# A change to a kernel

A Trainium2 kernel in Tile for eight cores. Each change is traced through the code before it is run; then its result is given, and at the end why.

## The reference

~~~python
import math
import jax, jax.numpy as jnp
from jax import lax
import numpy as np
D_MODEL = 1024
BATCH = 1
SEQ = 512
DEPTH = 2
N_MIXERS = 2
N_CONV = (DEPTH + 1) // 2
N_ATTN = DEPTH // 2
CONV_WIDTH = 31
N_HEADS = 16
HEAD_DIM = D_MODEL // N_HEADS
BLOCK_Q = 128
PEER_HEADS = 8
PEER_DQ = 256
PEER_DQH = PEER_DQ // 2
N_KEYS = 128
N_EXPERTS = N_KEYS * N_KEYS
PEER_TOPK = 16
PEER_CHUNK = 128
ADA_CHUNKS = 6
EPS = 1e-6
kernel_name = 'hybrid_conv_stickbreak_peer_adaln'
def _rmsnorm(x, g):
    x32 = x.astype(jnp.float32)
    y = x32 * lax.rsqrt(jnp.mean(x32 * x32, axis=-1, keepdims=True) + EPS)
    return y.astype(x.dtype) * g
def _layernorm(x, g, b):
    x32 = x.astype(jnp.float32)
    mu = jnp.mean(x32, axis=-1, keepdims=True)
    var = jnp.mean(jnp.square(x32 - mu), axis=-1, keepdims=True)
    y = (x32 - mu) * lax.rsqrt(var + EPS)
    return y.astype(x.dtype) * g + b
def _conformer_conv(h, w_in, b_in, w_dw, b_dw, ln_g, ln_b, w_out, b_out):
    a, gate = jnp.split(h @ w_in + b_in, 2, axis=-1)
    u = a * jax.nn.sigmoid(gate)
    u = lax.conv_general_dilated(
        u, w_dw[:, None, :], window_strides=(1,),
        padding=[(CONV_WIDTH - 1, 0)],
        dimension_numbers=('NWC', 'WIO', 'NWC'),
        feature_group_count=D_MODEL) + b_dw
    u = jax.nn.silu(_layernorm(u, ln_g, ln_b))
    return u @ w_out + b_out
def _stick_breaking_attention(h, w_qkv, w_o):
    B, S, _ = h.shape
    qkv = (h @ w_qkv).reshape(B, S, 3, N_HEADS, HEAD_DIM)
    q = jnp.transpose(qkv[:, :, 0], (0, 2, 1, 3))
    k = jnp.transpose(qkv[:, :, 1], (0, 2, 1, 3))
    v = jnp.transpose(qkv[:, :, 2], (0, 2, 1, 3))
    scale = 1.0 / math.sqrt(HEAD_DIM)
    outs = []
    for blk in range(S // BLOCK_Q):
        q0 = blk * BLOCK_Q
        kend = q0 + BLOCK_Q
        qb = q[:, :, q0:kend]
        kb = k[:, :, :kend]
        vb = v[:, :, :kend]
        z = jnp.einsum('bhqd,bhkd->bhqk', qb, kb).astype(jnp.float32) * scale
        t_idx = q0 + jnp.arange(BLOCK_Q)[:, None]
        s_idx = jnp.arange(kend)[None, :]
        mask = s_idx < t_idx
        log_beta = jax.nn.log_sigmoid(z)
        log_1m = jnp.where(mask, -jax.nn.softplus(z), 0.0)
        log_w = log_beta + lax.cumsum(log_1m, axis=3, reverse=True) - log_1m
        a = jnp.where(mask, jnp.exp(log_w), 0.0).astype(vb.dtype)
        outs.append(jnp.einsum('bhqk,bhkd->bhqd', a, vb))
    o = jnp.concatenate(outs, axis=2)
    o = jnp.transpose(o, (0, 2, 1, 3)).reshape(B, S, N_HEADS * HEAD_DIM)
    return o @ w_o
def _peer(h, w_q, sub_keys, u_tab, v_tab):
    B, S, D = h.shape
    T = B * S
    hf = h.reshape(T, D)
    q = (hf @ w_q).reshape(T, PEER_HEADS, 2, PEER_DQH)
    s = jnp.einsum('thcd,hcnd->thcn', q, sub_keys).astype(jnp.float32)
    top_s, top_i = lax.top_k(s, PEER_TOPK)
    cand = (top_s[:, :, 0, :, None] + top_s[:, :, 1, None, :]).reshape(
        T, PEER_HEADS, PEER_TOPK * PEER_TOPK)
    best_s, best_c = lax.top_k(cand, PEER_TOPK)
    i1 = jnp.take_along_axis(top_i[:, :, 0], best_c // PEER_TOPK, axis=-1)
    i2 = jnp.take_along_axis(top_i[:, :, 1], best_c % PEER_TOPK, axis=-1)
    experts = i1 * N_KEYS + i2
    gates = jax.nn.softmax(best_s, axis=-1).astype(h.dtype)
    n_chunk = T // PEER_CHUNK
    hk = PEER_HEADS * PEER_TOPK
    xs = hf.reshape(n_chunk, PEER_CHUNK, D)
    es = experts.reshape(n_chunk, PEER_CHUNK, hk)
    gs = gates.reshape(n_chunk, PEER_CHUNK, hk)
    def chunk(args):
        xc, ec, gc = args
        u_sel = u_tab[ec]
        act = jax.nn.gelu(jnp.einsum('tkd,td->tk', u_sel, xc), approximate=False) * gc
        return jnp.einsum('tk,tkd->td', act, v_tab[ec])
    y = lax.map(chunk, (xs, es, gs))
    return y.reshape(B, S, D)
def setup_float32(seed: int = 0) -> dict:
    key = jax.random.key(0)
    ks = jax.random.split(key, 24)
    D = D_MODEL
    n = jax.random.normal
    f = jnp.float32
    inv = D ** -0.5
    return {
        'x': n(ks[0], (BATCH, SEQ, D), f),
        'c': n(ks[1], (BATCH, D), f),
        'ada_w': n(ks[2], (DEPTH, D, ADA_CHUNKS * D), f) * (0.5 * inv),
        'ada_b': n(ks[3], (DEPTH, ADA_CHUNKS * D), f) * 0.01,
        'norm_mix_g': 1.0 + 0.02 * n(ks[4], (DEPTH, D), f),
        'norm_ffn_g': 1.0 + 0.02 * n(ks[5], (DEPTH, D), f),
        'cv_w_in': n(ks[6], (N_CONV, D, 2 * D), f) * inv,
        'cv_b_in': n(ks[7], (N_CONV, 2 * D), f) * 0.01,
        'cv_w_dw': n(ks[8], (N_CONV, CONV_WIDTH, D), f) * CONV_WIDTH ** -0.5,
        'cv_b_dw': n(ks[9], (N_CONV, D), f) * 0.01,
        'cv_ln_g': 1.0 + 0.02 * n(ks[10], (N_CONV, D), f),
        'cv_ln_b': n(ks[11], (N_CONV, D), f) * 0.01,
        'cv_w_out': n(ks[12], (N_CONV, D, D), f) * inv,
        'cv_b_out': n(ks[13], (N_CONV, D), f) * 0.01,
        'sb_w_qkv': n(ks[14], (N_ATTN, D, 3 * N_HEADS * HEAD_DIM), f) * inv,
        'sb_w_o': n(ks[15], (N_ATTN, N_HEADS * HEAD_DIM, D), f) * (N_HEADS * HEAD_DIM) ** -0.5,
        'pk_w_q': n(ks[16], (DEPTH, D, PEER_HEADS * PEER_DQ), f) * inv,
        'pk_keys': n(ks[17], (DEPTH, PEER_HEADS, 2, N_KEYS, PEER_DQH), f) * PEER_DQH ** -0.5,
        'pk_u': n(ks[18], (DEPTH, N_EXPERTS, D), f) * inv,
        'pk_v': n(ks[19], (DEPTH, N_EXPERTS, D), f),
        'final_g': 1.0 + 0.02 * n(ks[20], (D,), f),
    }
def reference_float32(x, c, ada_w, ada_b, norm_mix_g, norm_ffn_g, cv_w_in, cv_b_in, cv_w_dw,
              cv_b_dw, cv_ln_g, cv_ln_b, cv_w_out, cv_b_out, sb_w_qkv, sb_w_o,
              pk_w_q, pk_keys, pk_u, pk_v, final_g):
    c_act = jax.nn.silu(c)
    for i in range(DEPTH):
        mod = (c_act @ ada_w[i] + ada_b[i])[:, None, :]
        sh1, sc1, g1, sh2, sc2, g2 = jnp.split(mod, ADA_CHUNKS, axis=-1)
        h = _rmsnorm(x, norm_mix_g[i]) * (1.0 + sc1) + sh1
        j = i // N_MIXERS
        if i % N_MIXERS == 0:
            m = _conformer_conv(h, cv_w_in[j], cv_b_in[j], cv_w_dw[j], cv_b_dw[j],
                                cv_ln_g[j], cv_ln_b[j], cv_w_out[j], cv_b_out[j])
        else:
            m = _stick_breaking_attention(h, sb_w_qkv[j], sb_w_o[j])
        x = x + g1 * m
        h = _rmsnorm(x, norm_ffn_g[i]) * (1.0 + sc2) + sh2
        x = x + g2 * _peer(h, pk_w_q[i], pk_keys[i], pk_u[i], pk_v[i])
    return _rmsnorm(x, final_g)
_drawn_inputs = setup_float32
def setup_float32(seed=0):
    import zlib
    import numpy as np
    out = dict(_drawn_inputs(seed))
    spreads = {}
    factors = {'norm_mix_g': 2.736,
     'cv_b_in': 4.221,
     'cv_b_dw': 3.205,
     'cv_ln_g': 2.922,
     'cv_ln_b': 4.126,
     'cv_b_out': 3.014,
     'final_g': 2.939}
    for name, (base, spread) in spreads.items():
        noise = np.random.default_rng([zlib.crc32(name.encode()), seed]).standard_normal(out[name].shape)
        drawn = base * np.exp(spread * noise) if base else spread * noise
        out[name] = __import__('jax').numpy.asarray(drawn.astype(out[name].dtype))
    for name, factor in factors.items():
        out[name] = (out[name] * factor).astype(out[name].dtype)
    return out
def setup_inputs():
    return {k: jnp.asarray(v).astype(jnp.bfloat16) for k, v in setup_float32(0).items()}
def reference(**inputs):
    out = reference_float32(**{k: v.astype(jnp.float32) for k, v in inputs.items()})
    return jax.tree.map(lambda v: v.astype(jnp.bfloat16), out)
~~~

## The kernel

This version passes the check below. Parts that the changes do not touch are left out, as marked.

~~~python
from concourse import mybir
import concourse.bass as bass
BF = mybir.dt.bfloat16
F16 = mybir.dt.float16
F32 = mybir.dt.float32
I32 = mybir.dt.int32
ALU = mybir.AluOpType
ACTF = mybir.ActivationFunctionType
AX = mybir.AxisListType
ET = mybir.EngineType
S8 = ("core_a", "core_b", "hbm")
GROUPS = [list(range(8))]
# ... lines 13 to 15 left out
def input_shard_spec():
    return {
# ... lines 18 to 23 left out
        "pk_u": (None, S8, None),
        "pk_v": (None, S8, None),
    }
def kernel(tc, ins, outs):
    nc = tc.nc
    out = outs[0]
    V, A, P, T, SP = nc.vector, nc.scalar, nc.gpsimd, nc.tensor, nc.sync
    pid = SP.partition_id()
    with (
        tc.sbuf_pool(name="c", bufs=1) as cp,
        tc.sbuf_pool(name="big", bufs=1) as big,
        tc.psum_pool(name="psum", bufs=8) as pp,
    ):
        def psum(dt=F32, n=None):
            return pp.tile([128, n or (512 if dt == F32 else 1024)], dt, name="ps", tag="ps")
        def exchange(dst, src, **kw):
            with tc.collective(replica_groups=GROUPS, shared_outs=[dst], sems=1) as cc:
                inc = cc.remote_dma_broadcast_einops(dst, src, remote_sem=cc.sems[0], **kw)
                cc.wait_inc(cc.sems[0], inc, acquire=[dst], expected_ns=2500)
        def reduce_exchange(dst, src, pattern):
            with tc.collective(replica_groups=GROUPS, shared_ins=[src], shared_outs=[dst], sems=1) as cc:
                inc = cc.remote_dma_broadcast_einops(dst, src, remote_sem=cc.sems[0], reduce=pattern, op=ALU.add)
                cc.wait_inc(cc.sems[0], inc, acquire=[dst], acquire_for_writing=[src], expected_ns=2500)
# ... lines 47 to 49 left out
        def load(out_, in_, depth=2):
            i = SP.dma_start(out=out_, in_=in_)
            if len(flight) >= depth:
                tc.add_manual_dep(i.ins, flight[-depth].ins.name, SYNC, reason="bound the loads in flight")
            flight.append(i)
            return i
        vgm = big.tile([16, 128], BF, name="vgm", offset=65536)
        vgf = big.tile([16, 128], BF, name="vgf", offset=65792)
        vr = cp.tile([34, 128], BF, name="vr")
        vw = cp.tile([32, 128], BF, name="vw")
        cT = cp.tile([128, 1], BF, name="cT")
        def rows(ap):
            return ap.rearrange("(r q) -> r q", q=128)
        A.dma_start(out=cT[:], in_=ins["c"][0, :].rearrange("(p o) -> p o", o=1))
        csig = cp.tile([128, 1], F32, name="csig")
        adab = cp.tile([96, 128], BF, name="adab")
        V.memset(csig[:], 0.0)
        with tc.manual_schedule(engines={ET.Activation}):
            A.activation(csig[:], csig[:], ACTF.Sigmoid)
            A.dma_start(out=adab[:], in_=ins["ada_b"].rearrange("l (r q) -> (l r) q", q=128))
            A.dma_start(out=vgm[:], in_=ins["norm_mix_g"].rearrange("l (r q) -> (l r) q", q=128))
            A.activation(csig[:], cT[:], ACTF.Sigmoid)
            A.dma_start(out=vw[0:31, :], in_=ins["cv_w_dw"][0])
            A.dma_start(out=vw[31:32, :], in_=ins["cv_b_dw"][0:1, :])
            A.dma_start(out=vgf[:], in_=ins["norm_ffn_g"].rearrange("l (r q) -> (l r) q", q=128))
        ada = [big.tile([128, 6144], BF, name=f"ada{l}", offset=81920 + 12288 * l) for l in range(2)]
        def load_ada(l, *parts):
            for i in parts:
                load(ada[l][:, 1024 * i:1024 * i + 1024], ins["ada_w"][l, :, 1024 * i:1024 * i + 1024], depth=3)
        xt = [cp.tile([128, 2, 1024], BF, name=f"xt{h}", tag="ob", bufs=2) for h in range(2)]
        win = big.tile([128, 8, 256], BF, name="win", offset=24576)
        winm = big.tile([128, 8, 256], F16, name="winm", offset=61440)
        xs = [big.tile([32, 1024], BF, name=f"xs{h}", offset=28672 + 2048 * h) for h in range(2)]
        def load_x(h):
            for i in range(2):
                load(xt[h][:, i, :], ins["x"][0, 256 * h + 128 * i:256 * h + 128 * i + 128, :], depth=3)
        load_ada(0, 0, 1)
        load_x(0)
        for g in (1, 0):
            for k in (0, 4):
                load(win[:, k:k + 4, 128 * g:128 * g + 128], ins["cv_w_in"][0, 128 * k:128 * k + 512, bass.ds(pid * 128 + 1024 * g, 128)].rearrange("(k p) f -> p k f", p=128), depth=3)
            if g == 1:
                SP.dma_start(out=vr[32:34, :], in_=ins["cv_b_in"][0].rearrange("(g q) -> g q", q=1024)[:, bass.ds(pid * 128, 128)])
                for (r0, v) in ((0, ins["cv_ln_g"][0, :]), (8, ins["cv_ln_b"][0, :]), (16, ins["cv_b_out"][0, :]), (24, ins["final_g"][:])):
                    SP.dma_start(out=vr[r0:r0 + 8, :], in_=rows(v))
        P.memset(winm[:, 0, 0:1], 0.0)
        load_x(1)
        load_ada(0, 2, 3, 4, 5)
        wo, wq, kn, nat, vt, UT = {}, {}, {}, {}, {}, {}
        RA, RB = 0, 32768
        def load_wo(m, src):
            wo[m] = big.tile([128, 8, 1024], BF, name=f"wo{m}", offset=65536)
            for k in range(8):
                load(wo[m][:, k, :], src[128 * k:128 * k + 128, :], depth=2 if m else 3)
        def load_routing(l):
            wq[l] = cp.tile([128, 8, 256], BF, name="wq")
            for k in (0, 4):
                load(wq[l][:, k:k + 4, :], ins["pk_w_q"][l, 128 * k:128 * k + 512, :].rearrange("(k p) f -> p k f", p=128), depth=2 if l else 3)
            kn[l] = cp.tile([128, 2, 128], BF, name="kn")
            SP.dma_start(out=kn[l][:], in_=ins["pk_keys"][l, 0].rearrange("c n d -> n c d"))
# ... lines 110 to 116 stand in the diff
                load(vt[l, a][:], ins["pk_v"][l, 128 * a:128 * a + 128, :])
        for h in range(2):
            SP.dma_start(out=xs[h][:], in_=ins["x"][0, bass.ds(pid * 32 + 256 * h, 32), :])
        load_u(0, 0)
        load_wo(0, ins["cv_w_out"][0])
        load_u(0, 1, 2, 3, 4)
        load_routing(0)
        load_u(0, *range(5, 9))
        onesf = cp.tile([128, 128], F32, name="onesf")
        P.memset(onesf[:], 1.0)
        id16 = cp.tile([128, 128], F16, name="id16")
        P.affine_select(out=id16[:], in_=onesf[:], pattern=[[-1, 128]], compare_op=ALU.is_equal, fill=0.0, base=0, channel_multiplier=1)
        idb = cp.tile([128, 128], BF, name="idb")
        V.tensor_copy(idb[:], id16[:])
        mean16 = cp.tile([128, 128], F16, name="mean16")
        V.memset(mean16[:], 1.0 / 1024.0)
        meanb = cp.tile([128, 128], BF, name="meanb")
        V.memset(meanb[:], 1.0 / 1024.0)
        epsc = cp.tile([128, 1], F32, name="epsc")
        P.memset(epsc[:], -0.5)
        u = cp.tile([128, 544], F16, name="u")
        V.memset(u[:, 0:32], 0.0)
        ca = cp.tile([128, 1], F16, name="ca")
        va = cp.tile([128, 128], F32, name="va")
        vc = cp.tile([128, 34], F32, name="vc")
        vwc = cp.tile([128, 32], F32, name="vwc")
        gmix = [va[:, 8 * l:8 * l + 8] for l in range(2)]
        gffn = [va[:, 16 + 8 * l:24 + 8 * l] for l in range(2)]
        lng, lnb, bout, fing = vc[:, 0:8], vc[:, 8:16], vc[:, 16:24], vc[:, 24:32]
        bin0, bin1, wdw, bdw = vc[:, 32:33], vc[:, 33:34], vwc[:, 0:31], vwc[:, 31:32]
        SH = [128, 8, 32]
        def flat(ap):
            return ap.rearrange("p a b -> p (a b)")
        def rsqrt(y, v, n):
            t = cp.tile([128, n], F32, name=f"nt{n}", tag=f"nt{n}", bufs=2)
            w = cp.tile([128, n], F32, name=f"nw{n}", tag=f"nw{n}", bufs=2)
            V.tensor_scalar(out=y.bitcast(I32), in0=v.bitcast(I32), scalar1=-0.5, scalar2=1597463007.0, op0=ALU.mult, op1=ALU.add)
            V.tensor_tensor(out=t[:], in0=y, in1=y, op=ALU.mult)
            V.tensor_scalar(out=y, in0=y, scalar1=0.37480021, scalar2=None, op0=ALU.mult)
            V.tensor_tensor(out=t[:], in0=t[:], in1=v, op=ALU.mult)
            V.scalar_tensor_tensor(out=w[:], in0=t[:], scalar=-3.337006270686025, in1=t[:], op0=ALU.add, op1=ALU.mult)
            V.scalar_tensor_tensor(out=y, in0=w[:], scalar=5.005098142192727, in1=y, op0=ALU.add, op1=ALU.mult)
        M = [None, None]
        msums = {}
        def mod_sums(l, j0, j1, i0=None, i1=None):
            i0, i1 = (j0, j1) if i0 is None else (i0, i1)
            pm = psum()
            if (l, j0) not in msums:
                msums[l, j0] = cp.tile([128, 8 * (j1 - j0)], F32, name=f"ms{l}{j0}")
            for b in range(8 * i0, 8 * i1):
                T.matmul(pm[:, b:b + 1], ada[l][:, 128 * b:128 * b + 128], ca[:], start=b == 8 * i0, stop=True, skip_group_check=True)
            A.copy(msums[l, j0][:, 8 * (i0 - j0):8 * (i1 - j0)], pm[:, 8 * i0:8 * i1])
        def mod_send(l, j0, j1):
            mg = cp.tile([128, 8, 8 * (j1 - j0)], F32, name=f"mg{l}{j0}", tag="mg")
            exchange(mg[:], msums[l, j0][:], repeat="R p j -> S p R j")
            msums[l, j0] = mg
        def mod_use(l, j0, j1):
            mg = msums[l, j0]
            if j0 == 0:
                M[l] = cp.tile([128, 6, 8], F32, name=f"m{l}")
            m = M[l][:, j0:j1, :]
            V.tensor_reduce(out=flat(m), in_=mg[:].rearrange("p r j -> p j r"), axis=AX.X, op=ALU.add)
            V.tensor_tensor(out=flat(m), in0=flat(m), in1=va[:, 32 + 48 * l + 8 * j0:32 + 48 * l + 8 * j1], op=ALU.add)
            for (j, g) in ((1, gmix[l]), (4, gffn[l])):
                if j0 <= j < j1:
                    V.scalar_tensor_tensor(out=M[l][:, j, :], in0=M[l][:, j, :], scalar=1.0, in1=g, op0=ALU.add, op1=ALU.mult)
        def mod(l, name):
            return M[l][:, ("b1", "a1", "g1", "b2", "a2", "g2").index(name), :]
        kT = {}
        def transpose_keys(l):
            kT[l] = cp.tile([128, 2, 128], BF, name="kT")
            ps = psum(BF)
            for c in range(2):
                T.transpose(ps[:, 128 * c:128 * c + 128], kn[l][:, c, :], idb[:])
            V.tensor_copy(flat(kT[l][:]), ps[:, 0:256])
        def transpose_u(l, *tiles):
            for a in tiles:
                UT[l, a] = big.tile([128, 1024], BF, name=f"UT{l}{a}", offset=(RB if l else RA) + 2048 * a)
                ps = psum(BF)
                for c in range(8):
                    T.transpose(ps[:, 128 * c:128 * c + 128], nat[l, a][:, 128 * c:128 * c + 128], idb[:])
                eng = V.tensor_copy if a in ((0, 11, 13, 15) if l else (4, 6, 8)) else A.copy
                eng(UT[l, a][:], ps[:])
        def rstd_of(h, sqb, eng=None):
            pv = psum()
            for k in range(8):
                T.matmul(pv[:, 0:32], meanb[:], sqb[:, k, :], start=k == 0, stop=k == 7)
            ve = cp.tile([128, 32], F32, name=f"ve{h}")
            V.tensor_scalar(out=ve[:], in0=pv[:, 0:32], scalar1=EPS, scalar2=None, op0=ALU.add)
            rs = cp.tile([128, 32], F32, name=f"rs{h}")
            if eng is P:
                P.tensor_tensor(out=rs[:], in0=ve[:], in1=epsc[:].to_broadcast([128, 32]), op=ALU.pow)
            else:
                rsqrt(rs[:], ve[:], 32)
            return rs
        xres = [cp.tile(SH, F32, name=f"xres{h}") for h in range(2)]
        sqx = [cp.tile(SH, BF, name=f"sqx{h}") for h in range(2)]
        xa = [cp.tile(SH, F32, name=f"xa{h}") for h in range(2)]
        hall = [None, None]
        def residual(h, pz, g, j0, j1, square=None):
            n = j1 - j0
            d = cp.tile([128, 8, 32], F32, name=f"dres{h}")
            V.tensor_tensor(out=d[:, j0:j1, :], in0=pz[:, 0:32 * n].rearrange("p (a b) -> p a b", b=32), in1=bc(g[:, j0:j1], [128, n, 32], 2), op=ALU.mult)
            V.tensor_tensor(out=xres[h][:, j0:j1, :], in0=xres[h][:, j0:j1, :], in1=d[:, j0:j1, :], op=ALU.add)
            if square is A:
                A.activation(flat(sqx[h][:, j0:j1, :]), flat(xres[h][:, j0:j1, :]), ACTF.Square)
            else:
                V.tensor_tensor(out=sqx[h][:, j0:j1, :], in0=xres[h][:, j0:j1, :], in1=xres[h][:, j0:j1, :], op=ALU.mult)
        def project_residual(h, src, w, g1, square=None):
            pj = psum()
            for j in range(8):
                for k in range(8):
                    T.matmul(pj[:, 32 * j:32 * j + 32], w[:, k, 128 * j:128 * j + 128], src[:, k, :], start=k == 0, stop=k == 7)
            residual(h, pj, g1, 0, 8, square)
        def normed_gather(h, a, b, mid=None, eng=None):
            V.tensor_tensor(out=xa[h][:], in0=xres[h][:], in1=bc(a, SH, 2), op=ALU.mult)
            if mid:
                mid()
            r = rstd_of(h, sqx[h], eng)
            V.tensor_tensor(out=xa[h][:], in0=xa[h][:], in1=bc(r[:], SH, 1), op=ALU.mult)
            hm = cp.tile(SH, F16, name=f"hm{h}")
            V.tensor_tensor(out=hm[:], in0=xa[h][:], in1=bc(b, SH, 2), op=ALU.add)
            t = cp.tile([128, 8, 256], F16, name=f"hall{h}")
            exchange(t[:], flat(hm[:]), repeat="R p f -> S p R f")
# ... lines 241 to 244 left out
        fr = [cp.tile([128, 7, 128], F32, name=f"fr{h}", tag="oa", bufs=2) for h in range(2)]
        bb = cp.tile([128, 2], F32, name="bb")
        b1h = cp.tile([128, 8], F16, name="b1h")
        xT = [big.tile([128, 8, 256], BF, name=f"xT{h}", offset=16384 + 4096 * h) for h in range(2)]
        diag = big.tile([128, 31, 128], BF, name="diag", offset=106496)
# ... lines 250 to 256 left out
        def conv_norm(h, tiles=(0, 1)):
            junk = [cp.tile([128, 1024], F16, name="junk", tag="gs", bufs=2) for _ in range(2)]
# ... lines 259 to 273 left out
        def conv_transpose(h, mid=None):
            for i, eng in ((0, A.copy if h else V.tensor_copy), (1, A.copy if h else V.tensor_copy)):
                ps = psum(BF)
# ... lines 277 to 334 left out
        def conv_residual_in(h):
            ps = psum(BF)
# ... lines 337 to 460 left out
        def onehots(l, h):
            gate, i1v, i2v = RT[h][:, 0:32], RT[h][:, 32:64], RT[h][:, 64:96]
            i1i = cp.tile([128, 2, 32], I32, name="i1i")
            ob = [cp.tile([128, 128, 16], F16, name="ob", tag="ob", bufs=2) for _ in range(2)]
            shp = [128, 128, 16]
            V.tensor_copy(i1i[:, 0, :], i1v)
            V.tensor_tensor(out=ob[0][:], in0=iotan[:], in1=bc(i2v[:, 0:16], shp, 1), op=ALU.is_equal)
# ... lines 468 to 477 left out
            for p in range(2):
                if p:
                    V.tensor_tensor(out=ob[p][:], in0=iotan[:], in1=bc(i2v[:, 16:32], shp, 1), op=ALU.is_equal)
                oa = cp.tile(shp, F16, name="oa", tag="oa", bufs=2)
                s4 = [128, 16, 8, 16]
                V.tensor_tensor(
                    out=oa[:].rearrange("p (h l) t -> p h l t", l=8),
                    in0=bc(ohi[:, :, 16 * p:16 * p + 16], s4, 2), in1=bc(olo[:, :, 16 * p:16 * p + 16], s4, 1), op=ALU.mult)
                onehot[h, p] = (ob[p], oa)
        def gates(l, h, p):
            ob, oa = onehot[h, p]
            gs = cp.tile([128, 8, 16, 16], F16, name="gs", tag="gs", bufs=2)
            gsv = gs[:].rearrange("p r i t -> p (r i) t")
            for q4 in range(4):
                pgm = psum()
                for tt in range(4):
                    t = 4 * q4 + tt
                    T.matmul(pgm[:, 128 * tt:128 * tt + 128], ob[:, :, t], oa[:, :, t], start=True, stop=True)
                A.copy(gsv[:, :, 4 * q4:4 * q4 + 4], pgm[:].rearrange("p (t i) -> p i t", i=128))
            if p == 0:
                gr[h] = big.tile([128, 2, 8, 16, 16], F16, name=f"gr{l}{h}", offset=98304 + 8192 * h)
            exchange(gr[h][:, p].rearrange("p r i t -> p r (i t)"), gs[:].rearrange("p r i t -> p r (i t)"), rearrange="R p S f -> S p R f")
        def expert_in(l, h, p):
            if p == 0:
                act[h] = big.tile([128, 16, 256], F16, name=f"act{l}{h}", offset=81920 + 8192 * h)
            pu = psum()
            for b in range(2):
                for c in range(8):
                    T.matmul(pu[:, 256 * b:256 * b + 256], UT[l, 2 * p + b][:, 128 * c:128 * c + 128], hall[h](c), start=c == 0, stop=c == 7)
# ... lines 507 to 512 left out
        def expert_out(l, h, j, n, last):
            yp = yr[h, "out"] if (h, "out") in yr else None
            if yp is None:
                yp = cp.tile([128, 8, 4, 32], F16, name="yp", tag=f"yp{h}", bufs=1 + h)
# ... lines 517 to 519 left out
            for b in range(n):
                for a in range(16):
                    T.matmul(pv[:, 256 * b:256 * b + 256], vt[l, a][:, 128 * (j + b):128 * (j + b) + 128], act[h][:, a, :], start=a == 0, stop=a == 15)
# ... lines 523 to 534 left out
            if last:
                m = j + n - j0
                src = yp[:, :, 0:m, :].rearrange("p s j t -> p s (j t)")
                summed = h == 0 or j0 == 0
                if summed:
                    t = cp.tile([128, 32 * m], F16, name=f"yq{h}", tag=f"yq{h}", bufs=2)
                    reduce_exchange(t[:], src, "R p S f -> S p f")
                else:
                    t = cp.tile([128, 8, 32 * m], F16, name=f"yr{h}", tag=f"yr{h}", bufs=2)
                    exchange(t[:], src, rearrange="R p S f -> S p R f")
# ... lines 545 to 555 left out
        wqkv = cp.tile([128, 8, 384], BF, name="wqkv")
        attn_off = [98304]
        def attn_tile(cols, name):
            t = big.tile([128, cols], F16, name=name, offset=attn_off[0])
            attn_off[0] += 2 * cols
            return t
        def attn_qkv(h, mid):
            pv = psum()
            for k in range(8):
                T.matmul(pv[:, 0:256], wqkv[:, k, 256:384], hall[h](k), start=k == 0, stop=k == 7)
            vT = cp.tile([128, 256], F16, name="vT")
            A.copy(vT[:], pv[:, 0:256])
            pq = psum()
            for s in range(2):
                for k in range(8):
                    T.matmul(pq[:, 256 * s:256 * s + 256], wqkv[:, k, 128 * s:128 * s + 128], hall[h](k), start=k == 0, stop=k == 7)
            qk[h] = attn_tile(512, f"qk{h}")
            A.mul(qk[h][:, 0:256], pq[:, 0:256], 0.125)
            V.tensor_copy(qk[h][:, 256:512], pq[:, 256:512])
            pt = psum(F16)
            for i in range(2):
                T.transpose(pt[:, 128 * i:128 * i + 128], vT[:, 128 * i:128 * i + 128], id16[:])
            vv[h] = attn_tile(256, f"vv{h}")
            V.tensor_copy(vv[h][:], pt[:, 0:256])
            mid()
# ... lines 581 to 624 left out
        idf = big.tile([128, 128], F32, name="idf", offset=65536)
        same = big.tile([128, 4, 32], F32, name="same", offset=66048)
        fgt = big.tile([128, 2, 128], BF, name="fgt", offset=66560)
        same16 = big.tile([128, 8, 16], F32, name="same16", offset=67072)
        fgt16 = big.tile([128, 128], BF, name="fgt16", offset=67584)
# ... lines 630 to 633 left out
                incs = [cc.remote_dma_broadcast_einops(o, i, remote_sem=cc.sems[1 + n], **kw) for n, (o, i, kw) in enumerate(sends)]
                cc.wait_inc(cc.sems[0], inc, acquire=[dst], acquire_for_writing=[part], expected_ns=2500)
                for n, (o, _, _) in enumerate(sends):
                    cc.wait_inc(cc.sems[1 + n], incs[n], acquire=[o], expected_ns=2500)
        def output_constants():
            P.affine_select(out=idf[:], in_=onesf[:], pattern=[[-1, 128]], compare_op=ALU.is_equal, fill=0.0, base=0, channel_multiplier=1)
            V.tensor_reduce(out=same[:, 0, :], in_=idf[:].rearrange("p (j t) -> p t j", t=32), axis=AX.X, op=ALU.add)
            V.tensor_scalar(out=same[:, 0, :], in0=same[:, 0, :], scalar1=1.0 / 1024.0, scalar2=None, op0=ALU.mult)
            V.tensor_copy(same[:, 1:4, :], bc(same[:, 0, :], [128, 3, 32], 1))
            V.tensor_reduce(out=same16[:, 0, :], in_=idf[:].rearrange("p (j t) -> p t j", t=16), axis=AX.X, op=ALU.add)
            V.tensor_scalar(out=same16[:, 0, :], in0=same16[:, 0, :], scalar1=1.0 / 1024.0, scalar2=None, op0=ALU.mult)
            V.tensor_copy(same16[:, 1:8, :], bc(same16[:, 0, :], [128, 7, 16], 1))
            for j in range(8):
                SP.dma_start(out=fgt16[16 * j:16 * j + 16, :], in_=ins["final_g"][128 * j:128 * j + 128].unsqueeze(0).to_broadcast([16, 128]))
            for j in range(4):
                SP.dma_start(out=fgt[32 * j:32 * j + 32, :, :], in_=ins["final_g"][:].rearrange("(q j p) -> j q p", j=4, p=128)[j].unsqueeze(0).to_broadcast([32, 2, 128]))
        def output_begin(h):
            for q in range(2):
                pfin[h, q] = psum()
                T.matmul(pfin[h, q][:, 0:128], flat(xres[h][:, 4 * q:4 * q + 4, :]), idf[:], start=True, stop=False, skip_group_check=True)
        def output_add(h, j0):
            t, m, summed = yr[h, "in", j0]
            q, lo = j0 // 4, 32 * (j0 % 4)
            dst = pfin[h, q][lo:lo + 32 * m, 0:128]
            for r in range(1 if summed else 8):
                T.matmul(dst, t[:] if summed else t[:, r, :], id16[:], start=False, stop=True, skip_group_check=True)
        fss = {}
        def output_squares(h, q):
            if q == 0:
                fss[h] = cp.tile([128, 2], F32, name=f"fss{h}", tag=f"fss{h}", bufs=1)
            sq = cp.tile([128, 128], F32, name=f"fsq{h}", tag="junkf", bufs=1)
            A.activation(sq[:], pfin[h, q][:, 0:128], ACTF.Square, accum_out=fss[h][:, q:q + 1])
        def output(h):
            pm = psum()
            for q in range(2):
                T.matmul(pm[:, 0:1], flat(same[:]), fss[h][:, q:q + 1], start=q == 0, stop=q == 1)
            ve = cp.tile([128, 1], F32, name=f"fve{h}", tag=f"fve{h}", bufs=1)
            V.tensor_scalar(out=ve[:], in0=pm[:, 0:1], scalar1=EPS, scalar2=None, op0=ALU.add)
            rs = cp.tile([128, 1], F32, name=f"frs{h}", tag=f"frs{h}", bufs=1)
            P.tensor_tensor(out=rs[:], in0=ve[:], in1=epsc[:], op=ALU.pow)
            os_ = [cp.tile([128, 128], BF, name=f"os{h}{q}", tag=f"os{q}", bufs=1) for q in range(2)]
            for q in range(2):
                V.scalar_tensor_tensor(out=os_[q][:], in0=pfin[h, q][:, 0:128], scalar=rs[:], in1=fgt[:, q, :], op0=ALU.mult, op1=ALU.mult)
            pfin[h, "os"] = os_
        def output_send(h):
            os_ = pfin[h, "os"]
            oall = [big.tile([32, 8, 4, 128], BF, name=f"oall{h}{q}", offset=32768 + 16384 * h + 8192 * q) for q in range(2)]
            send_later([(oall[q][:], os_[q][:], {"repeat": "R (j t) f -> S t R j f", "sizes": {"t": 32}}) for q in range(2)])
            for q in range(2):
                SP.dma_start(out=out[0, 256 * h:256 * h + 256, 512 * q:512 * q + 512].rearrange("(r t) d -> t r d", t=32), in_=oall[q][:].rearrange("t r j f -> t r (j f)"))
        yt = {}
        def tail_begin():
            xf = xa[1][:].rearrange("p a b -> p (a b)").rearrange("p (q j t) -> p q j t", q=2, t=16)
            V.tensor_copy(xf, xres[1][:].rearrange("p j (q t) -> p q j t", t=16))
            for q in range(2):
                pfin[1, q] = psum()
                T.matmul(pfin[1, q][:, 0:128], flat(xa[1][:, 4 * q:4 * q + 4, :]), idf[:], start=True, stop=False, skip_group_check=True)
        def tail_out(q, j, n=2, summed=False):
            j0 = j - j % 4
            if j == j0:
                yt[q] = cp.tile([128, 8, 4, 16], F16, name="yt", tag="yp1", bufs=2)
            pv = psum()
            for b in range(n):
                for a in range(16):
                    av = act[1][:, a, :].rearrange("p (s q t) -> p q s t", q=2, t=16)[:, q]
                    T.matmul(pv[:, 128 * b:128 * b + 128], vt[1, a][:, 128 * (j + b):128 * (j + b) + 128], av, start=a == 0, stop=a == 15)
            for b in range(n):
                dst = yt[q][:, :, j - j0 + b, :]
                y = pv[:, 128 * b:128 * b + 128].rearrange("p (s t) -> p s t", t=16)
                g2 = mod(1, "g2")[:, j + b:j + b + 1]
                if (j + b) % 2:
                    V.tensor_scalar(out=dst, in0=y, scalar1=g2, scalar2=None, op0=ALU.mult)
                else:
                    A.mul(dst, y, g2)
            if j + n == j0 + 4:
                src = yt[q][:].rearrange("p s j t -> p s (j t)")
                if summed:
                    t = cp.tile([128, 64], F16, name="yq1", tag="yq1", bufs=2)
                    if (q, j0) in ((0, 4), (1, 0)):
                        yt["later"] = (t[:], src)
                    else:
                        reduce_exchange(t[:], src, "R p S f -> S p f")
                else:
                    t = cp.tile([128, 8, 64], F16, name="yr1", tag="yr1", bufs=2)
                    exchange(t[:], src, rearrange="R p S f -> S p R f")
                yt[q, j0] = (t, summed)
        def tail_add(q, j0):
            t, summed = yt[q, j0]
            for r in range(1 if summed else 8):
                yt["mm"] = T.matmul(pfin[1, q][16 * j0:16 * j0 + 64, 0:128], t[:] if summed else t[:, r, :], id16[:], start=False, stop=True, skip_group_check=True)
        def tail_squares(q):
            ss = cp.tile([128, 1], F32, name=f"fss1{q}", tag=f"fss{q}")
            sq = cp.tile([128, 128], F32, name="fsq1", tag="junkf", bufs=1)
            A.activation(sq[:], pfin[1, q][:, 0:128], ACTF.Square, accum_out=ss[:])
            yt[q, "ss"] = ss
        def tail_scale(q):
            pm = psum()
            T.matmul(pm[:, 0:1], flat(same16[:]), yt[q, "ss"][:], start=True, stop=True)
            og = big.tile([128, 128], F32, name=f"og{q}", offset=67840 + 512 * q)
            V.tensor_tensor(out=og[:], in0=pfin[1, q][:, 0:128], in1=fgt16[:], op=ALU.mult)
            ve = cp.tile([128, 1], F32, name=f"fve1{q}", tag=f"fve{q}")
            V.tensor_scalar(out=ve[:], in0=pm[:, 0:1], scalar1=EPS, scalar2=None, op0=ALU.add)
            rs = cp.tile([128, 1], F32, name=f"frs1{q}", tag=f"frs{q}")
            P.tensor_tensor(out=rs[:], in0=ve[:], in1=epsc[:], op=ALU.pow)
            ot = cp.tile([128, 128], BF, name="ot", tag=f"os{q}", bufs=1)
            V.tensor_scalar(out=ot[:], in0=og[:], scalar1=rs[:], scalar2=None, op0=ALU.mult)
            yt[q, "ot"] = ot
        def tail_output(q):
            ot = yt[q, "ot"]
            oall = big.tile([16, 8, 8, 128], BF, name=f"oallt{q}", offset=(49152, 32768)[q])
            if q:
                exchange(oall[:], ot[:], repeat="R (j t) f -> S t R j f", sizes={"t": 16})
            else:
                send_later([(oall[:], ot[:], {"repeat": "R (j t) f -> S t R j f", "sizes": {"t": 16}})])
            yt[q, "all"] = oall
        def tail_store(q, after=None):
            oall = yt[q, "all"]
            i = SP.dma_start(out=out[0, 256:512, :].rearrange("(r q t) d -> q t r d", q=2, t=16)[q], in_=oall[:].rearrange("t r j f -> t r (j f)"))
            if after:
                tc.add_manual_dep(i.ins, after.ins.name, SYNC, reason="leave the DMA queues to the last exchange")
        def warm(n):
            ps = psum()
            for _ in range(n):
                T.matmul(ps[:, 0:128], mean16[:], mean16[:], start=True, stop=True)
        with tc.manual_schedule(engines={ET.PE}):
            with tc.manual_schedule(engines={ET.Activation, ET.DVE, ET.Pool}):
                V.tensor_tensor(out=ca[:], in0=csig[:], in1=cT[:], op=ALU.mult)
                mod_sums(0, 0, 2)
                mod_send(0, 0, 2)
                def vectors():
                    ps = psum(BF)
                    T.transpose(ps[:, 0:16], vgm[:], idb[0:16, 0:16])
                    T.transpose(ps[:, 32:128], adab[:], idb[0:96, 0:96])
                    conv_norm(0, (0,))
                    A.copy(va[:, 0:16], ps[:, 0:16])
                    A.copy(va[:, 32:128], ps[:, 32:128])
                    mod_use(0, 0, 2)
                    V.tensor_copy(b1h[:], mod(0, "b1"))
                conv_transpose(0, vectors)
                conv_norm(0, (1,))
                ps = psum(BF)
                T.transpose(ps[:, 0:32], vw[:], idb[0:32, 0:32])
                T.transpose(ps[:, 32:48], vgf[:], idb[0:16, 0:16])
                conv_rstd(0)
                warm(8)
                V.tensor_copy(vwc[:], ps[:, 0:32])
                conv_weights(1)
                diagonals(A, 9, 13)
                def small():
                    V.tensor_copy(va[:, 16:32], ps[:, 32:48])
                    V.tensor_copy(vc[:], psr[:, 0:34])
                    conv_weights(0)
                conv_in(0, 1)
                psr = psum(BF)
                T.transpose(psr[:, 0:34], vr[:], idb[0:34, 0:34])
                conv_rows(0, small)
# ... lines 790 to 837 left out
            load_u(0, *range(9, 16))
# ... lines 839 to 858 left out
                    expert_in(l, 0, 7)
                scores(l, 1, lambda: expert_in(l, 1, 0))
                choose(l, 1)
                if l == 0:
                    mod_send(1, 0, 6)
                    mod_use(1, 0, 6)
                expert_in(l, 1, 1)
                gates(l, 0, 0)
                expert_in(l, 1, 2)
                gates(l, 0, 1)
                expert_in(l, 1, 3)
                expert_in(l, 1, 4)
                expert_in(l, 1, 5)
                if l == 0:
                    send_choices(l, 1)
                weigh(l, 0)
                expert_in(l, 1, 6)
                if l == 1:
                    send_choices(l, 1)
                onehots(l, 1)
                expert_in(l, 1, 7)
            def peer_out_a(l):
                expert_out(l, 0, 0, 2, False)
                gates(l, 1, 0)
                expert_out(l, 0, 2, 2, True)
                gates(l, 1, 1)
                expert_out(l, 0, 4, 2, False)
                weigh(l, 1)
                expert_out(l, 0, 6, 2, True)
            def hook0():
                transpose_u(0, 9, 10)
            def hook1():
                project_residual(1, yh[1], wo[0], mod(0, "g1"))
                transpose_u(0, 11)
            def hook2():
                normed_gather(1, mod(0, "a2"), mod(0, "b2"))
                choose(0, 0)
                transpose_u(0, 12, 13)
            with tc.manual_schedule(engines={ET.DVE}):
                peer_start(0, {0: hook0, 1: hook1, 2: hook2, 3: lambda: transpose_u(0, 14, 15), 5: lambda: mod_sums(1, 0, 6, 0, 2)})
            load_v(0)
            for k in range(3):
                load(wqkv[:, :, 128 * k:128 * k + 128], ins["sb_w_qkv"][0, :, bass.ds(pid * 128 + 1024 * k, 128)].rearrange("(k p) f -> p k f", p=128))
            load_wo(1, ins["sb_w_o"][0])
            with tc.manual_schedule(engines={ET.DVE}):
                peer_front(0)
            load_routing(1)
            load_u(1, *range(16))
            peer_out_a(0)
            expert_out(0, 1, 0, 2, False)
            reduce_out(0, 0, 0)
            reduce_out(0, 0, 4)
            expert_out(0, 1, 2, 1, False)
            normed_gather(0, mod(1, "a1"), mod(1, "b1"))
            expert_out(0, 1, 3, 1, True)
            expert_out(0, 1, 4, 2, False)
            attn_qkv(0, lambda: expert_out(0, 1, 6, 1, False))
            attn_scores(0, 0)
            attn_scores(0, 1)
            expert_out(0, 1, 7, 1, True)
            attn_sums(0, 0)
            attn_sums(0, 1)
            reduce_out(0, 1, 0)
            transpose_keys(1)
            transpose_u(1, 0, 1)
            reduce_out(0, 1, 4)
            attn_values(0)
            transpose_u(1, 2, 3, 4)
            normed_gather(1, mod(1, "a1"), mod(1, "b1"))
            transpose_u(1, 5)
            project_residual(0, orr[0], wo[1], mod(1, "g1"))
            transpose_u(1, 6, 7, 8)
            normed_gather(0, mod(1, "a2"), mod(1, "b2"))
            transpose_u(1, 9, 10, 11, 12)
            attn_qkv(1, lambda: transpose_u(1, 13))
            attn_scores(1, 0)
            attn_scores(1, 1)
            transpose_u(1, 14, 15)
            load_v(1)
            def finish_attention():
                project_residual(1, orr[1], wo[1], mod(1, "g1"))
            def both_sums():
                attn_sums(1, 0)
                attn_sums(1, 1)
            peer_start(1, {0: both_sums, 2: lambda: attn_values(1), 4: finish_attention})
            normed_gather(1, mod(1, "a2"), mod(1, "b2"))
            with tc.manual_schedule(engines={ET.DVE}):
                peer_front(1)
            output_constants()
            peer_out_a(1)
            output_begin(0)
            tail_begin()
            tail_out(0, 0)
            output_add(0, 0)
            output_squares(0, 0)
            tail_out(0, 2, 2, True)
            output_add(0, 4)
            output_squares(0, 1)
            tail_out(0, 4)
            output(0)
            tail_out(0, 6, 2, True)
            output_send(0)
            tail_out(1, 0)
            tail_add(0, 0)
            tail_out(1, 2, 1)
            tail_add(0, 4)
            tail_squares(0)
            tail_out(1, 3, 1, True)
            tail_scale(0)
            tail_output(0)
            tail_out(1, 4)
            tail_out(1, 6, 1)
            tail_out(1, 7, 1)
            tail_add(1, 0)
            warm(20)
            tail_add(1, 4)
            tail_store(0, yt["mm"])
            tail_squares(1)
            tail_scale(1)
            tail_output(1)
            tail_store(1)
~~~

## The check

Each version is built for the chip and then run in the instruction-level simulator with its race detector on. The run must end, and the outputs must be finite and agree with the reference within bounds. A version can fail by a data race, a semaphore race, a deadlock, NaN or inf, wrong values, a read of memory that it has not written, or a refusal by the build. The simulator fills memory that was never written with NaN and refuses most reads of bytes that still belong to an earlier tile. Tile gives a tile its slot at its first write; tiles of one tag take their slots in the order in which the code first writes them, while other ready work may be reordered; a deadlock over slots is found when the kernel is built. The race detector takes semaphore waits and drains, with what follows from them, as order. Queue order serves between TensorE's matmuls and transposes, except in the row-tile case below; on another engine it does not order a compute instruction's write after an earlier compute instruction's read, whatever the distance. It also counts as data races, when nothing orders them, two engines on one PSUM bank and 32-partition quadrant, reads included; two matmuls from different row tiles of one tiling mode into one bank and quadrant; and two Pool instructions in which different Q7 cores both read or both write the same 16 partitions, the cores being counted from each operand's start partition. A wait on an engine's compute instruction covers its earlier compute instructions. Most reads of SBUF or PSUM bytes last written under another tensor's name are refused, padding included.

## Change 1, to the kernel above

~~~diff
--- before.py
+++ after.py
@@ -110,7 +110,13 @@
         def load_u(l, *tiles):
             for a in tiles:
                 nat[l, a] = big.tile([128, 1024], BF, name=f"nat{l}{a}", offset=(RA if l else RB) + 2048 * a)
-                load(nat[l, a][:], ins["pk_u"][l, 128 * a:128 * a + 128, :], depth=2 if l else 3)
+                if l:
+                    for q in range(4):
+                        src = ins["pk_u"][l, 128 * a:128 * a + 128, :].rearrange("(b e) (c q d) -> q e b c d", e=32, q=4, d=32)[q]
+                        for b in range(4):
+                            load(nat[l, a][32 * q:32 * q + 32, :].rearrange("p (c b d) -> p b c d", b=4, d=32)[:, b], src[:, b], depth=8)
+                else:
+                    load(nat[l, a][:], ins["pk_u"][l, 128 * a:128 * a + 128, :], depth=3)
         def load_v(l):
             for a in range(16):
                 vt[l, a] = big.tile([128, 1024], BF, name=f"vt{l}{a}", offset=(RA if l else RB) + 2048 * a)
~~~

### Trace

1. The diff has one hunk, in `load_u`. The `nat[l, a]` tile, its name and its offset stay as they are. For `l == 0` the load is the same with `depth=3`. For `l == 1` one 128x1024 load with `depth=2` becomes sixteen loads per tile (q 0..3, b 0..3) with `depth=8`, through rearranged views of `pk_u` and of `nat`. No PSUM bank, pool tag or collective is named.

2. Shapes. The source `"(b e) (c q d) -> q e b c d"` with e=32, q=4, d=32 gives b=128/32=4 and c=1024/128=8. `[q]` leaves e b c d, and `src[:, b]` is [32, 8, 32]. The destination `nat[l, a][32 * q:32 * q + 32, :]` as `"p (c b d) -> p b c d"` has c=8, and `[:, b]` is [32, 8, 32]. Both sides match in shape and are bf16, so an SP DMA carries no cast. Partition steps stay in dim 0, and the innermost run is 32 elements, 64 bytes: slow but legal. The Trainium skill limits descriptors per HWDGE engine to 65,535; 32*8=256 runs per DMA are far below it.

3. Is every byte of `nat` written before it is read? For q=0, b=0 partitions 0..31 get columns 128c+0..31. For q=1, b=2 partitions 32..63 get columns 128c+64..95. For q=3, b=3 partitions 96..127 get columns 128c+96..127. Four partition groups times four column bands times eight c of 32 columns is 128x1024, each element once. Nothing is left unwritten.

4. Could the flight bound deadlock? `flight[-depth]` is always an earlier SP load, and `len(flight) >= depth` holds by then: far more than eight layer-0 loads were appended. The added edges run backward in queue order only. The first trip waits on the load eight places before; a middle trip, such as q=2, b=0 of a tile (its ninth load), waits on q=0, b=0 of that tile; the last, q=3, b=3, waits on q=1, b=3. No cycle comes from these edges.

5. Storage order. `nat1{a}` sits at RB + 2048a, where `vt0{a}` lived, and `UT1{a}` later takes the same offset. All sixteen writes go to one tile, and `transpose_u` reads that tile by `nat[l, a][:, 128 * c:128 * c + 128]`, which takes in bytes from all sixteen. Tile derives the RAW edges from those accesses and the release of `vt0{a}` from its accessors. The `UT` write comes from `ps` after the eight transposes. No unordered pair shows here.

6. Contents. The loads give nat[32q+e, 128c+32b+d] = U[32b+e, 128c+32q+d], where U is the 128-expert slice. Formerly nat[r, s] = U[r, s]. Within every 128x128 block the 32x32 sub-blocks now stand at exchanged positions, each sub-block itself not transposed. Does the reader make up for this?

7. The reader is `T.transpose(ps[:, 128 * c:128 * c + 128], nat[l, a][:, 128 * c:128 * c + 128], idb[:])` followed by the copy `eng(UT[l, a][:], ps[:])`, for both layers. The skill page on TensorE gives a PE transpose as a full 128x128 transpose, unlike VectorE's independent 32x32 blocks. So UT[32b+d, 128c+32q+e] = nat[32q+e, 128c+32b+d] = U[32b+e, 128c+32q+d].

8. The required value, by `expert_in`'s `T.matmul(..., UT[l, 2 * p + b][:, 128 * c:128 * c + 128], hall[h](c), ...)`, is UT[feature, 128c+expert] = U[expert, 128c+feature]. Number test: c=0, b=1, q=0, e=2, d=3. UT[35, 2] holds U[34, 3], but must hold U[2, 35]. For b=q, for instance UT[3, 2] = U[2, 3], it is right. Thus 4 of the 16 sub-blocks of each block are right and 12 are wrong.

9. Could a permutation of the contraction cancel it? `hall[h](c)` gives features in one order per c, while the error mixes expert index with feature index between sub-blocks. A dot product of one expert's row becomes pieces of four experts' rows against unmatched features. No reordering of x or of experts undoes that. The printed consumer of `nat` is only `transpose_u`, which the hunk leaves alone.

10. Size. Layer 1's activations become essentially unrelated to the reference, apart from the quarter that matches; gelu, gates, `vt` and g2 carry them into the output. The values stay finite, as `pk_u` entries are merely misplaced. The second layer's whole PEER term is wrong at its own magnitude, not at rounding level.

11. Weighing: shapes, coverage, ordering and slots close. The layout fault in steps 7 to 8 is met on every schedule, for all 16 tiles on all cores. The forecast is finite but wrong outputs.

Verdict before the run: it gives wrong values (chance of passing: 3 in 100).

### Result

The version gave wrong values.

~~~text
AssertionError: relative error 1.326620e-01 > 2e-2
assert 0.1326619706575523 < 0.02
~~~

## Trying a fix

Steps 7 and 8 found this fault: the relative error of 1.326620e-01 against 2e-2 comes from `T.transpose` over `load_u(1)`'s exchanged sub-blocks. The repair supplies the reader that this layout suits, VectorE's independent 32x32 transposes, and keeps the sixteen loads per tile.

~~~diff
--- before.py
+++ after.py
@@ -199,8 +199,11 @@
             for a in tiles:
                 UT[l, a] = big.tile([128, 1024], BF, name=f"UT{l}{a}", offset=(RB if l else RA) + 2048 * a)
+                if l:
+                    V.transpose(UT[l, a][:], nat[l, a][:])
+                    continue
                 ps = psum(BF)
                 for c in range(8):
                     T.transpose(ps[:, 128 * c:128 * c + 128], nat[l, a][:, 128 * c:128 * c + 128], idb[:])
-                eng = V.tensor_copy if a in ((0, 11, 13, 15) if l else (4, 6, 8)) else A.copy
+                eng = V.tensor_copy if a in (4, 6, 8) else A.copy
                 eng(UT[l, a][:], ps[:])
         def rstd_of(h, sqb, eng=None):
~~~

Each 32x32 block is transposed in place of its grid, so UT[32q+d, 128c+32b+e] becomes nat[32q+e, 128c+32b+d], which is U[32b+e, 128c+32q+d], as `expert_in` needs. Source at RA and destination at RB are disjoint, and both tiles are bf16. Layer 1 takes no PSUM tile here any more. The risks are the builder's acceptance of a 1024-column operand and the moved VectorE work; both look small beside the exact layout match. Chance of passing: 85 in 100.

The patched version passed the check.

The run confirms that the layout and the 1024-column `V.transpose` agree with the reference within bounds; the patched version was not run on a chip. The patch cures the fault and keeps all sixteen loads per tile. It gives up layer 1's split of the PSUM copies, in which `A.copy` took twelve of sixteen tiles: VectorE now does all sixteen transposes. Layer 0 keeps its path, and the printed code shows no other reader of `nat`.

## Why change 1 failed

A permuted load is correct only when the load and the transpose that reads it together give the layout that the consumer needs. The rule comes from the index arithmetic and from the Trainium skill's page on VectorE, whose transpose covers 32x32 blocks only. Before the change, the plain load fitted the full transpose by TensorE. By the same arithmetic a chip would compute wrong values too (not run).

The trace in hindsight. The forecast was right, and by the real cause; steps 6 to 8 decided it. Recounted: [32, 8, 32] on both sides, 256 runs of 64 bytes per DMA, sixteen DMAs covering 128x1024 once, and 4 of 16 sub-blocks right; all hold. The eight-back load edges recount too. Step 5 is false in its addresses: for `l == 1`, `(RA if l else RB)` puts `nat1{a}` at RA + 2048a, where `UT0{a}` lived, and `UT1{a}` goes to RB + 2048a, the place of `vt0{a}`, not to the offset of `nat1{a}`. Its finding of no unordered pair leaned on Tile's dependency tracking; the pass of the patched version, which keeps these loads and offsets, fits that finding. Step 10's size is borne out only as finite and beyond the bound.

To carry over. When a load's access pattern is changed to pre-arrange blocks for a transpose, compose it with the transpose that actually reads the tile: TensorE's covers 128x128, VectorE's only 32x32 blocks, and one concrete element from a sub-block off the diagonal of the 4x4 grid, such as UT[35, 2], exposes a mismatch of this kind. An element of a diagonal sub-block, such as UT[3, 2], does not.
